# A change to a kernel

A Trainium2 kernel in Tile. Each change is traced through the code before it is run; then its result is given, and at the end why.

## The inputs

From the reference program:

~~~python
D_MODEL = 1024
BATCH = 1
SEQ = 1024
DEPTH = 2
N_CONV_LAYERS = DEPTH // 2
N_ATTN_LAYERS = DEPTH - N_CONV_LAYERS
N_HEADS = 8
HEAD_DIM = D_MODEL // (2 * N_HEADS)
V_HEAD_DIM = 2 * HEAD_DIM
CONV_WIDTH = 31
FFN_CONV_WIDTH = 3
D_FF = ((8 * D_MODEL // 3 + 255) // 256) * 256
N_BUCKETS = 32
MAX_DISTANCE = 128
MAX_EXACT = N_BUCKETS // 2
Q_BLOCK = 128
EPS = 1e-6
kernel_name = "yoco_conformer_diffattn_hybrid"
_drawn_inputs = setup_inputs
def setup_inputs(seed: int = 0) -> dict:
    key = jax.random.key(seed)
    ks = jax.random.split(key, 25)
    f32 = jnp.float32
    def nrm(k, shape, s):
        return jax.random.normal(k, shape, f32) * s
    D, F, H, A, Bn = D_MODEL, D_FF, N_HEADS, N_CONV_LAYERS, N_ATTN_LAYERS
    return {
        "x": nrm(ks[0], (BATCH, SEQ, D), 1.0),
        "c": nrm(ks[1], (BATCH, D), 1.0),
        "mod_w": nrm(ks[2], (DEPTH, D, 6 * D), D ** -0.5),
        "mod_b": nrm(ks[3], (DEPTH, 6 * D), 0.02),
        "norm_g": 1.0 + nrm(ks[4], (DEPTH, 4, D), 0.05),
        "cm_w1": nrm(ks[5], (A, D, 2 * D), D ** -0.5),
        "cm_b1": nrm(ks[6], (A, 2 * D), 0.02),
        "cm_dw": nrm(ks[7], (A, CONV_WIDTH, D), CONV_WIDTH ** -0.5),
        "cm_dwb": nrm(ks[8], (A, D), 0.02),
        "cm_ln_g": 1.0 + nrm(ks[9], (A, D), 0.05),
        "cm_ln_b": nrm(ks[10], (A, D), 0.02),
        "cm_w2": nrm(ks[11], (A, D, D), D ** -0.5),
        "cm_b2": nrm(ks[12], (A, D), 0.02),
        "kv_norm_g": 1.0 + nrm(ks[13], (D,), 0.05),
        "w_k": nrm(ks[14], (D, H * 2 * HEAD_DIM), D ** -0.5),
        "w_v": nrm(ks[15], (D, H * V_HEAD_DIM), D ** -0.5),
        "w_q": nrm(ks[16], (Bn, D, H * 2 * HEAD_DIM), D ** -0.5),
        "lam": nrm(ks[17], (Bn, 4, HEAD_DIM), 0.1),
        "subln_g": 1.0 + nrm(ks[18], (Bn, V_HEAD_DIM), 0.05),
        "w_o": nrm(ks[19], (Bn, H * V_HEAD_DIM, D), (H * V_HEAD_DIM) ** -0.5),
        "rel_bias": nrm(ks[20], (N_BUCKETS, H), 0.5),
        "ffn_w_in": nrm(ks[21], (DEPTH, D, 2 * F), D ** -0.5),
        "ffn_dw": nrm(ks[22], (DEPTH, FFN_CONV_WIDTH, 2 * F), FFN_CONV_WIDTH ** -0.5),
        "ffn_dwb": nrm(ks[23], (DEPTH, 2 * F), 0.02),
        "ffn_w_out": nrm(ks[24], (DEPTH, F, D), F ** -0.5),
    }
def setup_inputs(seed=0):
    import zlib
    import numpy as np
    out = dict(_drawn_inputs(seed))
    spreads = {}
    factors = {'cm_b1': 4.677, 'cm_ln_b': 3.483, 'lam': 3.822, 'ffn_dwb': 3.51}
    for name, (base, spread) in spreads.items():
        noise = np.random.default_rng([zlib.crc32(name.encode()), seed]).standard_normal(out[name].shape)
        drawn = base * np.exp(spread * noise) if base else spread * noise
        out[name] = __import__('jax').numpy.asarray(drawn.astype(out[name].dtype))
    for name, factor in factors.items():
        out[name] = (out[name] * factor).astype(out[name].dtype)
    return out
~~~

## The kernel

This version passes the check below. Parts that the changes do not touch are left out, as marked.

~~~python
import itertools
import math
from contextlib import ExitStack
import numpy as np
import concourse.bass as bass
import concourse.tile as tile
from concourse import mybir
from concourse.masks import make_identity
from concourse._compat import with_exitstack
F32 = mybir.dt.float32
F32R = mybir.dt.float32r
I32 = mybir.dt.int32
# ... lines 13 to 15 left out
P = 128
S = 1024
D = 1024
KC = D // P
NT = 4
HALF = 512
NH = 8
HD = 64
F = 2816
FC = F // P
CW = 31
HIST = CW - 1
EPS = 1e-6
LINIT = 0.8 - 0.6 * math.exp(-0.3)
NEG = -1e30
NRAW = 3
NW = 2
NS2 = 3
NHT = 8
NDG = 2
NXT = 2
NTAP = 3
NSG = 1
TA, TB = 7, 0
P1, P2, P3, P4 = 1, 1, 0.7, 1
BPOS = [6]
BMID = 4
GPOS = 2
XB = 0
SQA, SQB = 0, 8
NCB, CBE = 44, 60
MB = 10
AE, BE = 52, 52
FBN, WOP = 54, 6
ZB0 = 2
GW = 384
PARTS = [(0, 8), (8, 16), (16, 22)]
PARTS_LAST = [(0, 6), (6, 12), (12, 18), (18, 22)]
COLS = {}
NCOL0 = 2 * 6 * 8 + 2 * 4 * 8
_n = 0
for _name, _w in [("modb", 2 * 6 * 8), ("normg", 2 * 4 * 8), ("kvg", 8), ("b1", 16), ("dw", CW * 8),
                  ("dwb", 8), ("lng", 8), ("lnb", 8), ("fdw", 2 * 3 * 44), ("fdwb", 2 * 44), ("subg", 1)]:
# ... lines 59 to 65 stand in the diff
QS = 10
TOK = (1, 6, 2, 5, 3, 7, 4)
BANK = {1: 0, 2: 0, 6: 1, 5: 2, 3: 2, 7: 3, 4: 3}
OPEN = (1, 6, 5, 7)
BSRC = {1: (0, 0), 2: (0, 1), 3: (1, 1)}
TSRC = {5: (0, 0), 4: (0, 1), 7: (1, 0), 6: (1, 1)}
ASRC = {1: 0, 7: 1, 2: 2, 4: 3, 5: 4, 6: 5, 3: 6}
def interleave(main, *others):
    state = [[g, n, a, b, 0] for g, n, a, b in others]
    step = 0
    for _ in main:
        step += 1
        for st in state:
            g, n, a, b, done = st
            want = n if step >= b else int(n * max(0, step - a) / (b - a))
            while st[4] < want:
                if next(g, "end") == "end":
                    st[4] = 10 ** 9
                else:
                    st[4] += 1
    for st in state:
        for _ in st[0]:
            pass
def drain(g):
    for _ in g:
        pass
@with_exitstack
def trunk(ctx: ExitStack, tc: tile.TileContext, x, mw, cols, grow, w1, w2, wk, wv, wq, wo, win, wout, relb, onehot, lamr, out):
    nc = tc.nc
    V, A, G, T = nc.vector, nc.scalar, nc.gpsimd, nc.tensor
    dma = nc.sync.dma_start
    PSUM = bass.MemoryType.PSUM
    cst = ctx.enter_context(tc.tile_pool(name="cst", bufs=1))
    dr = ctx.enter_context(tc.tile_pool(name="dr", bufs=1, space=bass.MemoryType.DRAM))
    hT = ctx.enter_context(tc.tile_pool(name="hT", bufs=NHT))
    front = ExitStack()
    fc = front.enter_context(tc.tile_pool(name="fc", bufs=1))
    wp = front.enter_context(tc.tile_pool(name="wp", bufs=NW))
    big = front.enter_context(tc.tile_pool(name="big", bufs=1))
    pu = front.enter_context(tc.tile_pool(name="pu", bufs=2, space=PSUM))
    py = front.enter_context(tc.tile_pool(name="py", bufs=4, space=PSUM))
    pm = front.enter_context(tc.tile_pool(name="pm", bufs=2, space=PSUM))
    uid = [0]
    def nm(s):
        uid[0] += 1
        return f"{s}_{uid[0]}"
# ... lines 112 to 118 left out
        return pool.tile([P, 512], F32, tag=tag, name=nm(name or "P" + tag))
# ... lines 120 to 122 left out
    G.memset(ones, 1.0)
    crow = fc.tile([P, D], F32, name="crow")
    dma(out=crow, in_=grow[1].broadcast_to([P, D]))
    sv0 = cst.tile([P, NCOL0], F32, name="sv0")
    dma(out=sv0, in_=cols[:, 0:NCOL0])
# ... lines 128 to 149 left out
    def wsplit(src, mk=None):
        raw = wp.tile([P, 1024], F32, tag="raw", bufs=NRAW, name=nm("raw"))
        dma(out=raw, in_=src)
        plan["debt"] += plan["pool"]
        e = V
        if plan["debt"] >= 1.0:
            plan["debt"] -= 1.0
            e = G
        if mk is not None:
# ... lines 159 to 172 left out
    def hpair():
        return hT.tile([P, 512], F32R, tag="h", name=nm("hT")), hT.tile([P, 512], F32R, tag="l", name=nm("hT"))
# ... lines 175 to 185 left out
    def tokmm(act, wsrc, nh, evac, rows_in_turn=False, post=None):
# ... lines 187 to 196 left out
        if rows_in_turn:
            ws = [wsplit(wsrc(nh, pr)) for pr in range(n // 2)]
            for t in range(NT):
# ... lines 200 to 202 left out
                if post is not None:
# ... lines 204 to 206 left out
        for pr in range(n // 2):
            w = wsplit(wsrc(nh, pr))
            for f in (2 * pr, 2 * pr + 1):
# ... lines 210 to 214 left out
        if post is not None:
# ... lines 216 to 222 left out
    ALL = slice(0, D)
    def halfcols(nh):
        return slice(nh * 512, (nh + 1) * 512)
# ... lines 226 to 231 left out
    def transposing(xn, res, *outs, keep=None):
        for k in range(KC):
            ps = pbank(pm, "m")
            for t in range(NT):
                T.transpose(ps[:, t * P:(t + 1) * P], xn[t][:, k * P:(k + 1) * P], ident)
            for r, (mk, scale, shift) in zip(res, outs):
                hf = s2('hf')
                if shift is None:
                    A.activation(hf, ps, AF.Copy, scale=scale[:, k:k + 1])
                else:
                    A.activation(hf, ps, AF.Identity, bias=shift[:, k:k + 1], scale=scale[:, k:k + 1])
                if keep is not None:
                    dma(out=keep[k // 2][:, (k % 2) * 512:(k % 2 + 1) * 512], in_=hf)
                hi, lo = mk()
                V.tensor_copy(hi, hf)
                V.tensor_tensor(out=lo, in0=hf, in1=hi.bitcast(F32), op=ALU.subtract)
                r.append((hi, lo))
            yield
    def transposed(xn, mk, scale, shift):
        res = []
        drain(transposing(xn, [res], (mk, scale, shift)))
# ... lines 253 to 264 left out
    def load_late(y, src):
        xt = s4()
        G.tensor_copy(xt[0:1, 0:1], y[0:1, 0:1])
        dma(out=xt, in_=src)
# ... lines 269 to 288 left out
        dma(out=raw, in_=mw[l, v, k])
# ... lines 290 to 301 left out
    def mod_scale(l, v, g, r):
        yield from mod_col(l, v, r)
        mod_gain(l, g, r)
    def gate_row(l, v, g, r, gdr=None):
        m = sm(8)
        yield from mod_col(l, v, m)
        V.tensor_tensor(out=m, in0=m, in1=col("normg", (l * 4 + g) * 8, 8), op=ALU.mult)
        if gdr is None:
            gdr = dr.tile([1, D], F32, name=nm("gdr"))
        dma(out=gdr[0].rearrange("(k p) -> p k", p=P), in_=m)
        if r is not None:
# ... lines 313 to 317 left out
    def chain(*gs):
        for g in gs:
            yield from g
    xd = [[dr.tile([P, D], F32, name=f"xd{i}_{t}") for t in range(2 * NT)] for i in range(3)]
    def ffn(l, half, hT, y, gn, ss2, parts=PARTS, last=None):
        def wsrc(part):
            return lambda nh, pr: wout[l, nh, (part[0] // 2) + pr]
        for ip, part in enumerate(parts):
# ... lines 326 to 352 left out
            for nh in range(2):
                def evac(t, nh, ps):
                    sl = slice(nh * 512, (nh + 1) * 512)
# ... lines 356 to 359 left out
                def post(t, nh):
                    gated(y, t, nh, gn, ss2, G if last and nh == 1 else None)
# ... lines 362 to 364 left out
                yield from tokmm(gts, wsrc(part), nh, evac, last is not None and nh == 1 and end, post if end else None)
# ... lines 366 to 374 left out
    def glu(cv, half, c, psa, psg):
# ... lines 376 to 378 left out
        if half == 0:
            G.memset(u[:, 0:HIST], 0.0)
# ... lines 381 to 386 left out
    def conv(cv, c, u, res, csum, ntap, pool, tag):
# ... lines 388 to 402 left out
        if c == 1:
            G.tensor_tensor(out=csum, in0=res[0], in1=acc, op=ALU.add)
        elif c > 1:
            G.tensor_tensor(out=csum, in0=csum, in1=acc, op=ALU.add)
        yield
    def lnorm_stats(cs_, csum, npool, out):
# ... lines 409 to 411 left out
        for k in range(KC):
            V.scalar_tensor_tensor(out=cs_[k], in0=psm, scalar=-1.0 / D, in1=cs_[k], op0=ALU.mult, op1=ALU.add)
            if k < npool:
                sq = csum if k == 0 else s2()
                A.activation(sq, cs_[k], AF.Square)
                if k > 0:
                    G.tensor_tensor(out=csum, in0=csum, in1=sq, op=ALU.add)
# ... lines 419 to 431 left out
    def lnorm_silu(cs_, y, mk, res, pool=()):
        for k in range(KC):
            (G if k in pool else V).tensor_tensor(out=cs_[k], in0=cs_[k], in1=y, op=ALU.mult)
# ... lines 435 to 441 left out
    s_m0, sh_m0, s_f0, sh_f0, s_m1, sh_m1, s_f1, sh_f1 = [c8(f"mod{n}") for n in range(8)]
# ... lines 443 to 457 left out
    cv_open = ExitStack()
    cv = cv_open.enter_context(tc.tile_pool(name="cv", bufs=1))
# ... lines 460 to 472 left out
    trA = transposing(load_x(0), [hTs[0]], (hpair, s_m0, sh_m0))
# ... lines 474 to 497 left out
    for c in range(KC):
# ... lines 499 to 503 left out
        if mm is not None:
            nxt.append(glu(cv, 0, c + 2, *mm))
        drain(g)
        if c == XB:
            drain(transposing(load_x(1), [hTs[1]], (gpair, s_m0, sh_m0)))
# ... lines 509 to 512 left out
    dma(out=b2, in_=grow[0].broadcast_to([P, D]))
    def w2_half(half, zs, between=(), also=iter(())):
# ... lines 515 to 520 left out
        for nh in range(2):
            for _ in tokmm(zs, lambda nh, pr: w2[nh, pr], nh, evac, post=post):
# ... lines 523 to 531 left out
    drain(lnorm_silu(cA, rA[0], hpair, zA, (2, 5, 7)))
# ... lines 533 to 536 left out
    hA = transposed(xn, hpair, s_f0, sh_f0)
    cB, rB = [], []
    sumB = cv.tile([P, 512], F32, tag='csum', name='sumB')
    def conv_b():
        for c in range(KC):
            yield from conv(cv, c, us[c], cB, sumB, TB, pm, "m")
        yield from lnorm_stats(cB, sumB, SQB, rB)
    yA, ssA = ytiles("yf"), sm(8)
    f = ffn(0, 0, hA, yA, gn_f0, ssA)
# ... lines 546 to 549 left out
    xnA = residual(yA, ssA, 0, lambda t: xd[0][t], lambda t: xd[1][t])
    qd = [[dr.tile([P, 2, 512], F32, name=f"qd{h}_{half}") for half in range(2)] for h in range(NH)]
    kd = [dr.tile([P, 2, S], F32, name=f"kd{h}") for h in range(NH)]
    vd = [dr.tile([NT, P, 2, D], F32, name=f"vd{half}") for half in range(2)]
    od = [[dr.tile([P, 512], F32, name=f"od{h}_{half}") for half in range(2)] for h in range(NH)]
    rbt = cst.tile([P, NH], F32, name="rbt")
    G.memset(rbt, 0.0)
    G.memset(rbt[32:64, :], NEG)
    dma(out=rbt[0:32, :], in_=relb)
    zcol = cst.tile([P, 1], F32, name="zcol")
    G.memset(zcol, 0.0)
    gd = []
    def strips():
        oh = s4()
        dma(out=oh[:, 0:GW], in_=onehot)
        for h in range(NH):
# ... lines 566 to 568 left out
            T.matmul(ps[:, 0:GW], lhsT=lh[:, 0:P], rhs=oh[:, 0:GW], start=True, stop=True)
            st = s2()
            V.tensor_copy(st[:, 0:GW], ps[:, 0:GW])
            V.tensor_scalar(st[:, 0:GW], st[:, 0:GW], st[:, 0:1], None, op0=ALU.subtract)
            g = dr.tile([P * GW], F32, name=f"gd{h}")
            dma(out=g.rearrange("(p w) -> p w", w=GW), in_=st[:, 0:GW])
            gd.append(g)
            yield
    def qkv(half, hq, hkv, also_q=iter(()), also_v=iter(())):
        def stored(ps, scale, dst):
            hl = big.tile([P, 1024], F32R, tag="yf", bufs=4, name=nm("hl"))
            hi, lo = hl[:, 0:512], hl[:, 512:1024]
            if scale is None:
                A.copy(hi, ps)
                V.tensor_tensor(out=lo, in0=ps, in1=hi.bitcast(F32), op=ALU.subtract)
            else:
                A.activation(hi, ps, AF.Copy, scale=scale)
                V.scalar_tensor_tensor(out=lo, in0=ps, scalar=scale, in1=hi.bitcast(F32), op0=ALU.mult, op1=ALU.subtract)
            dma(out=dst, in_=hl.bitcast(F32).rearrange("p (l t) -> p l t", l=2))
        for h in range(NH):
            next(also_q, None)
            ps = pbank(pu, "u")
            featmm(ps, [wsplit(wq[h])], hq)
            stored(ps, 0.125, qd[h][half])
        for h in range(NH):
            ps = pbank(pu, "u")
            featmm(ps, [wsplit(wk[h])], hkv)
            stored(ps, None, kd[h][:, :, half * 512:(half + 1) * 512])
        def evac(t, nh, ps):
            sl = slice(nh * 512, (nh + 1) * 512)
            stored(ps, None, vd[half][t][:, :, sl])
        for nh in range(2):
            for _ in tokmm(hkv, lambda nh, pr: wv[nh, pr], nh, evac):
                next(also_v, None)
        drain(also_v)
    def two_heads(xn):
        res = [], []
        return transposing(xn, res, (hpair, s_m1, sh_m1), (gpair, col("kvg", 0, 8), None)), *res
    trA, hqA, hkvA = two_heads(xnA)
    hB_in = w2_half(1, zB, also=trA)
    cv_open.close()
    plan['pool'] = P2
    hB = []
    qkv(0, hqA, hkvA, strips(), transposing(hB_in, [hB], (hpair, s_f0, sh_f0)))
    lmt = s4()
    dma(out=lmt[:, 0:256], in_=lamr.broadcast_to([P, 256]))
# ... lines 615 to 624 left out
    def attn(at, half, ssq):
        nkb_all = (half + 1) * NT
        pend = []
        for h in range(NH):
            K = at.tile([P, 2, 512], F32R, tag="K", name=nm("K"))
            Vh = [at.tile([P, NT, P], F32R, tag=f"V{hl}", name=nm("V")) for hl in range(2)]
            BT = at.tile([P, 256], F32, tag="BT", name=nm("BT"))
            for hl in range(2):
                dma(out=K.bitcast(F32)[hl * 64:(hl + 1) * 64], in_=kd[h][:, hl, 0:512].rearrange("(c d) t -> d c t", c=2))
                dma(out=Vh[hl].bitcast(F32), in_=vd[0][:, :, hl, h * P:(h + 1) * P].rearrange("k p e -> p k e"))
            skew = gd[h][P - 1:P - 1 + P * (GW - 1)].rearrange("(p w) -> p w", w=GW - 1)
            dma(out=BT, in_=skew[:, 0:256])
            for pr in range(2):
                at_a = []
                Q = at.tile([P, 2, 2, 256], F32R, tag="Q", name=nm("Q"))
                for hl in range(2):
                    for dup in range(2):
                        dma(out=Q.bitcast(F32)[dup * 64:(dup + 1) * 64, :, hl, :],
                            in_=qd[h][half][:, hl, pr * 256:(pr + 1) * 256].rearrange("(c d) t -> d c t", c=2))
                for tq in range(2):
                    if tq == 1 and pend:
                        pend.pop()()
                    tl = 2 * pr + tq
# ... lines 648 to 659 left out
                    for c in range(2):
# ... lines 661 to 663 left out
                        for a, b in segs:
                            ps = pbank(pm, "m", "Psc")
                            for hl in range(2):
                                T.matmul(ps[:, 0:b - a], lhsT=Q[:, c, hl, tq * P:(tq + 1) * P], rhs=K[:, c, a:b],
# ... lines 668 to 692 left out
                nkb = half * NT + 2 * pr + 2
                po = pbank(pm, "m", "Pav")
                for g0 in range(0, nkb, 4):
                    g1 = min(g0 + 4, nkb)
                    ah = at.tile([P, 4, 256], F32R, tag="ah", name=nm("ah"))
                    al = at.tile([P, 4, 256], F32R, tag="al", name=nm("al"))
                    for tq in range(2):
                        ge = min(g1, nkb - 1 + tq)
                        n = ge - g0
                        sl = slice(tq * P, (tq + 1) * P)
# ... lines 703 to 708 left out
                        if ge < g1:
                            G.memset(ah.bitcast(F32)[:, n:n + 1, sl], 0.0)
                            G.memset(al.bitcast(F32)[:, n:n + 1, sl], 0.0)
# ... lines 712 to 716 left out
                o = at.tile([P, 256], F32, tag='o', name=nm('o'))
                A.copy(o, po[:, 0:256])
                dma(out=od[h][half][:, pr * 256:(pr + 1) * 256], in_=o)
                sq = at.tile([P, 256], F32, tag='sq', name=nm('sq'))
                A.activation(sq, po[:, 0:256], AF.Square)
                def sums(h=h, pr=pr, sq=sq):
                    pq = pbank(pm, "m", "Psq")
                    for t in range(2):
                        T.matmul(pq[:, t:t + 1], lhsT=sq[:, t * P:(t + 1) * P], rhs=ones[:, 0:1], start=True, stop=True,
                                 skip_group_check=True)
                    i = h * NT + 2 * pr
                    V.tensor_copy(ssq[:, i:i + 2], pq[:, 0:2])
                pend.append(sums)
                yield
        for p in pend:
            p()
    NAT = NH * 6
    def wo_norm(ssq):
        V.tensor_scalar(ssq, ssq, 1.0 / (2 * HD), EPS, op0=ALU.mult, op1=ALU.add)
        return newton(ssq, sm(NH * NT), sm(NH * NT))
    def diagonals(dg, y):
        V.tensor_tensor(out=dg.rearrange("p (t q) -> p t q", q=P), in0=ident[:, None, :].broadcast_to([P, NT, P]),
                        in1=y[:, :, None].broadcast_to([P, NT, P]), op=ALU.mult)
    def wo_pre(half, yn, mk, act):
        for h in range(NH):
            if h % 2 == 0:
                o2 = big.tile([P, 1024], F32, tag="ym", bufs=4, name=nm("o2"))
                for i in range(2):
                    dma(out=o2[:, i * 512:(i + 1) * 512], in_=od[h + i][half])
            o = o2[:, (h % 2) * 512:(h % 2 + 1) * 512]
            dg = s2("dg")
            diagonals(dg, yn[:, h * NT:(h + 1) * NT])
            ps = pbank(pm, "m")
            T.matmul(ps, lhsT=ones, rhs=dg, start=True, stop=True)
            V.scalar_tensor_tensor(out=o, in0=o, scalar=subg, in1=ps, op0=ALU.mult, op1=ALU.mult)
            hi, lo = mk()
            split(hi, lo, o)
            act.append((hi, lo))
            yield
    def wo_half(half, act, gn, also=iter(())):
        y, ss2 = ytiles("ym"), sm(8)
        def evac(t, nh, ps):
            A.copy(y[t][:, halfcols(nh)], ps)
        def post(t, nh):
            gated(y, t, nh, gn, ss2)
        for nh in range(2):
            for _ in tokmm(act, lambda nh, pr: wo[nh, pr], nh, evac, post=post):
                if nh == 1:
                    next(also, None)
                    next(also, None)
        drain(also)
# ... lines 768 to 774 stand in the diff
    def blocks(t):
        return t.rearrange("p (k two j) -> p two k j", two=2, j=P)
    def sums_t(j, u, v, st):
        dma(out=u, in_=wout[1, 0, j])
        dma(out=v, in_=wout[1, 1, j])
        yield
        u0, u1, v0, v1 = u[:, 0:512], u[:, 512:1024], v[:, 0:512], v[:, 512:1024]
        for o, a, b in ((u0, v0, u0), (v0, v1, v0), (v1, v1, u0), (u1, u1, v1)):
            G.tensor_tensor(out=o, in0=a, in1=b, op=ALU.subtract)
            yield
        st(ftd[j][0], u)
        st(ftd[j][1], v)
    def sums_s(q, x, y, s, st):
        dma(out=y, in_=win[1, q + FC])
        yield
        (x0, x1), (y0, y1) = [[blocks(t)[:, i] for i in range(2)] for t in (x, y)]
        s_ = s.rearrange("p (k j) -> p k j", j=P)
        G.tensor_tensor(out=s_, in0=y0, in1=y1, op=ALU.add)
        yield
        G.tensor_tensor(out=y0, in0=x0, in1=y0, op=ALU.subtract)
        yield
        G.tensor_tensor(out=x0, in0=s_, in1=x0, op=ALU.subtract)
        yield
        G.tensor_tensor(out=x1, in0=x1, in1=x0, op=ALU.subtract)
        st(sxd[q], x)
        st(syd[q], y)
        st(s1d[q], s)
        yield
    def front_sums(js, qs):
        def p4():
            return pre_.tile([P, 1024], F32, tag="p4", bufs=NPRE, name=nm("p4"))
        held = []
        def st(out, in_):
            held.append((out, in_))
        def flush(n):
            while len(held) > n:
                o, i = held.pop(0)
                dma(out=o, in_=i)
        for j in js:
            g = sums_t(j, p4(), p4(), st)
            next(g)
            flush(0)
            yield
            yield from g
        for q in qs:
            x = p4()
            dma(out=x, in_=win[1, q])
            g = sums_s(q, x, p4(), pre_.tile([P, 512], F32, tag="p2", bufs=NPRE // 2, name=nm("p2")), st)
            next(g)
            flush(0)
# ... lines 825 to 831 stand in the diff
    gn_m1 = grow_tile()
    plan['pool'] = P3
    f = ffn(0, 1, hB, yB, gn_f0, ssB)
    interleave(itertools.islice(f, 60), (attn(at, 0, ssqA), NAT, 0, AE),
               (chain(gate_row(1, 2, 1, gn_m1, gd_m1), mod_scale(1, 4, 2, s_f1), mod_col(1, 3, sh_f1),
                       gate_row(1, 5, 3, None, gd_f1)), 32, 0, 60), (front_sums(range(FC // 2), range(QS, FC)), 5 * (FC // 2) + 6 * (FC - QS), 0, 60))
    ynA = wo_norm(ssqA)
    actA = []
    alongside(f, wo_pre(0, ynA, gpair, actA))
# ... lines 841 to 849 stand in the diff
    ab = att.enter_context(tc.tile_pool(name="ab", bufs=1, reuse_waits="tile"))
    psc = att.enter_context(tc.tile_pool(name="psc", bufs=2, space=PSUM, reuse_waits="tile"))
    ptr = att.enter_context(tc.tile_pool(name="ptr", bufs=1, space=PSUM, reuse_waits="tile"))
    pav = att.enter_context(tc.tile_pool(name="pav", bufs=1, space=PSUM, reuse_waits="tile"))
    pf = att.enter_context(tc.tile_pool(name="pf", bufs=1, space=PSUM, reuse_waits="tile"))
# ... lines 855 to 865 stand in the diff
    def bsm(n):
        return back.tile([P, n], F32, tag=f"sm{n}", bufs=6, name=nm("sm"))
    def bank(name="P"):
        return bpool[0].tile([P, 512], F32, tag="b", bufs=8, name=nm(name))
    def bnewton(v, n):
        y, t = bsm(n), bsm(n)
        return newton(v, y, t)
    def brms(ss, n):
        V.tensor_scalar(ss, ss, 1.0 / D, EPS, op0=ALU.mult, op1=ALU.add)
        return bnewton(ss, n)
    bplan = {"pool": 0.0, "debt": 0.0}
    def eng():
        bplan["debt"] += bplan["pool"]
        if bplan["debt"] >= 1.0:
            bplan["debt"] -= 1.0
            return G
        return V
    def split_by(hi, lo, src, e):
        A.copy(hi, src)
        e.tensor_tensor(out=lo, in0=src, in1=hi.bitcast(F32), op=ALU.subtract)
    def loaded(src, mk, e=None):
        r = b2k("raw")
        dma(out=r, in_=src)
        pr = mk()
        split_by(*pr, r, e or eng())
        return pr
    def bsquare(src, acc):
        junk = back.tile([P, 1024], mybir.dt.bfloat16, tag="s", bufs=NSS, name=nm("junk"))
        A.activation(junk[:, 0:src.shape[1]], src, AF.Square, accum_out=acc)
    H = {p: [] for p in range(1, 8)}
    H[1], H[2] = hA[0::2], hA[1::2]
    v4 = lambda t: t.rearrange("p (k j) -> p k j", j=P)
    fdx = [dr.tile([P, D], F32, name=f"fdx{q}") for q in range(FC)]
    class First:
        def __init__(self):
            self.u, self.pairs, self.raws = 0, {}, {}
        def load(self, q):
            if q < FC:
                x = b4k("rx")
                dma(out=x, in_=win[1, q])
                self.raws[q] = x
        def prep(self, q, e=None):
            if q >= FC:
                return
            x = self.raws[q]
            for i in range(2):
                hi, lo = wpair()
                src = blocks(x)[:, i]
                split_by(v4(hi), v4(lo), src, e or G)
                self.pairs[q, i] = hi, lo
# ... lines 916 to 922 stand in the diff
            if q >= FC:
                return
            if i == 0:
                self.ps, self.x = mk(), b4k("X")
            hi, lo = self.pairs.pop((q, i))
            ps = self.ps
            for j in range(4):
                ah, al = H[1 + i][j]
                w, v = hi[:, j * P:(j + 1) * P], lo[:, j * P:(j + 1) * P]
                T.matmul(ps, lhsT=w, rhs=ah, start=(i == 0 and j == 0), stop=False, skip_group_check=True)
                T.matmul(ps, lhsT=w, rhs=al, start=False, stop=False, skip_group_check=True)
                T.matmul(ps, lhsT=v, rhs=ah, start=False, stop=(j == 3), skip_group_check=True)
            A.copy(self.x[:, (1 - i) * 512:(2 - i) * 512], ps)
            if i == 1:
                store(fdx[q], self.x)
    first = First()
    bg = []
    waiting = []
    now = [None]
    def store(out, in_, steps=1):
        if now[0] is None:
            dma(out=out, in_=in_)
        else:
            waiting.append((now[0] + steps, out, in_))
    def stores(step):
        now[0] = step
        due = [w for w in waiting if step is None or w[0] <= step]
        waiting[:] = [w for w in waiting if step is not None and w[0] > step]
        for _, o, i in due:
            dma(out=o, in_=i)
    def tick(n=1):
        for _ in range(n):
            while bg and next(bg[0], "end") == "end":
                bg.pop(0)
    NTL = NH * NT
# ... lines 958 to 983 stand in the diff
            for half in range(2):
                dma(out=Vh[hl].bitcast(F32)[:, half * NT:(half + 1) * NT, :],
                    in_=vd[half][:, :, hl, h * P:(h + 1) * P].rearrange("k p e -> p k e"))
        VV[h] = Vh
    def scores(i, c):
        h, tl = divmod(i, NT)
        n = (NT + tl + 1) * P
        K, Q = KQ[h]
        ps = psc.tile([P, 1024], F32, tag="sc", name=nm("Psc"))
        for a, b in ((0, 512), (512, max(n, 768))):
            for hl in range(2):
                T.matmul(ps[:, a:b], lhsT=Q[c][:, hl * 512 + tl * P:hl * 512 + (tl + 1) * P], rhs=K[c][:, a:b],
                         start=(hl == 0), stop=(hl == 1))
        SC[i, c] = ps
    def maxima(i):
        h, tl = divmod(i, NT)
        n = (NT + tl + 1) * P
        mx = bsm(2)
        for c in range(2):
            p = ab.tile([P, 1024], F32, tag=f"p{c}", bufs=4 - 2 * c, name=nm("p"))
            V.tensor_tensor_reduce(out=p[:, 0:n], in0=SC.pop((i, c))[:, 0:n], in1=BW[h % 2][:, 1024 - n:1024], scale=-1.0,
                                   scalar=3e38, op0=ALU.add, op1=ALU.min, accum_out=mx[:, c:c + 1])
            PT[i, c] = p
        MX[i] = mx, bsm(1)
    def exps(i):
        n = (NT + i % NT + 1) * P
        mx, r1 = MX[i]
        for c in range(2):
            p = PT[i, c]
            A.activation(p[:, 0:n], p[:, 0:n], AF.Exp, bias=mx[:, c:c + 1], scale=-1.0,
                         accum_out=r0[:, i:i + 1] if c == 0 else r1)
    def difference(i):
        n = (NT + i % NT + 1) * P
        mx, r1 = MX.pop(i)
        V.reciprocal(r1, r1)
        V.scalar_tensor_tensor(out=r1, in0=r0[:, i:i + 1], scalar=neglam, in1=r1, op0=ALU.mult, op1=ALU.mult)
        p, p1 = PT[i, 0], PT.pop((i, 1))
        V.scalar_tensor_tensor(out=p[:, 0:n], in0=p1[:, 0:n], scalar=r1, in1=p[:, 0:n], op0=ALU.mult, op1=ALU.add)
    def turned(i):
        h, tl = divmod(i, NT)
        pr, tq = divmod(tl, 2)
        ah, al = AV[pr]
        nb = NT + tl + 1
        pt = ptr.tile([P, 1024], F32, tag="tr", name=nm("Ptr"))
        p = PT.pop((i, 0))
        for kb in range(nb):
            T.transpose(pt[:, kb * P:(kb + 1) * P], p[:, kb * P:(kb + 1) * P], ident)
        A.copy(ah[:, 0:nb, tq * P:(tq + 1) * P], v4(pt[:, 0:nb * P]))
        TR[i] = pt
    def turned_lo(i):
        h, tl = divmod(i, NT)
        pr, tq = divmod(tl, 2)
        nb = NT + tl + 1
        ah, al = AV[pr]
        sl = slice(tq * P, (tq + 1) * P)
        V.tensor_tensor(out=al[:, 0:nb, sl], in0=v4(TR.pop(i)[:, 0:nb * P]), in1=ah.bitcast(F32)[:, 0:nb, sl], op=ALU.subtract)
    def values(h, pr):
        ah, al = AV[pr]
        nkb = NT + 2 * pr + 2
        po = pav.tile([P, 512], F32, tag="av", name=nm("Pav"))
        Vh = VV[h]
        for kb in range(nkb):
            T.matmul(po[:, 0:256], lhsT=Vh[0][:, kb, :], rhs=ah[:, kb, :], start=(kb == 0), stop=False, skip_group_check=True)
            T.matmul(po[:, 0:256], lhsT=Vh[0][:, kb, :], rhs=al[:, kb, :], start=False, stop=False, skip_group_check=True)
# ... lines 1048 to 1054 stand in the diff
    def squares(po, sq):
        for t in range(2):
            T.matmul(po[:, 256 + t:257 + t], lhsT=sq[:, t * P:(t + 1) * P], rhs=ones[:, 0:1], start=True, stop=True,
                     skip_group_check=True)
    def fbank():
        return pf.tile([P, 512], F32, tag="f", name=nm("Pf"))
    def more(i):
        if i < 4 or i > 32 or i % 2 == 1:
            one_more(fbank)
        tick(2)
    def one_more(mk):
        first.unit(mk)
        if first.u % 2 == 0:
            q = first.u // 2
            if q < FC:
                first.load(q + 1)
                first.prep(q)
# ... lines 1072 to 1078 stand in the diff
    first.load(1)
    first.prep(0)
    bg.append(first.sums(0))
    pairs = {}
    for i in range(NTL + 5):
        if i % NT == 1 and i // NT + 1 < NH:
            load_kq(i // NT + 1)
        if i % NT == 0 and i < NTL:
            load_v(i // NT)
        stores(i)
        if i < NTL:
            maxima(i)
        if 0 <= i - 2 < NTL:
            turned(i - 2)
        if i < NTL:
            exps(i)
        if i + 1 < NTL:
            scores(i + 1, 0)
            scores(i + 1, 1)
        t = i - 3
        if i % 2 == 0 and 0 <= t < NTL:
            pairs[t] = values(t // NT, (t % NT) // 2)
        if t - 1 in pairs:
            squares(*pairs[t - 1])
        more(i)
        if 0 <= i - 2 < NTL:
            turned_lo(i - 2)
        if 0 <= i - 1 < NTL:
            difference(i - 1)
        if t - 1 in pairs:
            V.tensor_copy(ss[:, t - 2:t], pairs.pop(t - 1)[0][:, 256:258])
    stores(None)
    v = bsm(NTL)
    V.scalar_tensor_tensor(out=v, in0=r0, scalar=2.0 * HD * EPS, in1=r0, op0=ALU.mult, op1=ALU.mult)
    V.tensor_tensor(out=v, in0=ss, in1=v, op=ALU.add)
# ... lines 1114 to 1119 stand in the diff
    def row_pair(src):
        res = []
        for nh in range(2):
            t = w2k("gn")
            dma(out=t, in_=src[:, nh * 512:(nh + 1) * 512].broadcast_to([P, 512]))
            res.append(t)
        return res
    def bresidual(y, ts, ss2, n2, xin, xout, norm=True):
        n = len(ts)
        ss = bsm(n)
        V.tensor_tensor(out=ss, in0=ss2[:, ts[0]:ts[0] + n], in1=ss2[:, n2 + ts[0]:n2 + ts[0] + n], op=ALU.add)
        r = brms(ss, n)
        yield
        s1 = bsm(n)
        for i, t in enumerate(ts):
            for nh in range(2):
                xt = b2k("xt")
                dma(out=xt, in_=xin(t)[:, halfcols(nh)])
                a = y[t][:, halfcols(nh)]
                V.scalar_tensor_tensor(out=a, in0=a, scalar=r[:, i:i + 1], in1=xt, op0=ALU.mult, op1=ALU.add)
                if not norm:
                    dma(out=xout(t)[:, halfcols(nh)], in_=a)
            if norm:
                dma(out=xout(t), in_=y[t])
                bsquare(y[t], s1[:, i:i + 1])
            yield
        if norm:
            r = brms(s1, n)
            for i, t in enumerate(ts):
                V.tensor_scalar(y[t], y[t], r[:, i:i + 1], None, op0=ALU.mult)
            yield
    gn = b4k("gn")
    dma(out=gn, in_=gd_m1.broadcast_to([P, D]))
    act = []
    def wo_act():
        h = len(act)
        o, dg = b2k("o"), b2k("dg")
        dma(out=o, in_=od[h][1])
        diagonals(dg, yn[:, h * NT:(h + 1) * NT])
        ps = bank("Pn")
        T.matmul(ps, lhsT=ones, rhs=dg, start=True, stop=True)
        V.scalar_tensor_tensor(out=o, in0=o, scalar=subs, in1=ps, op0=ALU.mult, op1=ALU.mult)
        act.append(opair())
        split_by(*act[-1], o, V)
    y, ss2 = [b4k("y") for _ in range(NT)], bsm(8)
    def wo_weights(nh, pr):
        raw = b4k("wo")
        dma(out=raw, in_=wo[nh, pr])
        res = [wpair(), wpair()]
        for i in range(2):
            split_by(*res[i], raw[:, i * 512:(i + 1) * 512], G if i else V)
# ... lines 1171 to 1185 left out
    for nh in range(2):
        ps = [bank("Py") for _ in range(NT)]
        for pr in range(4 if nh == 0 else 2):
            w = wo_weights(nh, pr)
            for f in range(2):
                if len(act) < NH:
                    wo_act()
                for t in range(NT):
                    wo_mm(ps, t, 2 * pr + f, w[f])
# ... lines 1195 to 1197 left out
                wo_post(t, nh, ps)
    w = [wo_weights(1, pr) for pr in (2, 3)]
    for t in range(NT):
        for f in range(4, NH):
            wo_mm(ps, t, f, w[f // 2 - 2][f % 2])
        wo_post(t, 1, ps)
        tick(1)
    for _ in range(2):
        one_more(bank)
    for ts in ((0, 1), (2, 3)):
        one_more(bank)
        one_more(bank)
        drain(bresidual(y, ts, ss2, NT, lambda t: xd[1][NT + t], lambda t: xd[2][NT + t]))
    def bsub(o, a, b, e=None):
        (e or V).tensor_tensor(out=o, in0=a, in1=b, op=ALU.subtract)
    for kp in range(4):
        z = b4k("Z")
        dma(out=z, in_=hfd[kp])
        z1, z2 = z[:, 0:512], z[:, 512:1024]
        zz = [b2k("zz"), b2k("zz")]
        for two in range(2):
            k = 2 * kp + two
            ps = bank("Pt")
            for t in range(NT):
                T.transpose(ps[:, t * P:(t + 1) * P], y[t][:, k * P:(k + 1) * P], ident)
            A.activation(zz[two], ps, AF.Identity, bias=sh_f1[:, k:k + 1], scale=s_f1[:, k:k + 1])
        def put(i, src):
            pr = opair()
            split_by(*pr, src, V)
            H[i].append(pr)
        bsub(z1, zz[0], z1)
        bsub(zz[0], zz[1], zz[0])
        put(3, zz[1])
        bsub(zz[1], zz[1], z1)
        put(6, zz[1])
        bsub(z2, z2, zz[1])
        put(5, z1)
        put(7, zz[0])
        put(4, z2)
        for _ in range(3):
            one_more(bank)
        tick(2)
    while first.u < 2 * FC:
# ... lines 1241 to 1246 stand in the diff
        dma(out=dst[0][:, 0:512], in_=g0[:, 0:512])
        dma(out=dst[1], in_=g1)
        a, b = b2k("S"), b2k("S")
        G.tensor_tensor(out=a, in0=g0[:, 512:1024], in1=g1[:, 512:1024], op=ALU.add)
        yield
        bsub(b, a, g0[:, 0:512], G)
        yield
        bsub(g0[:, 512:1024], g0[:, 0:512], g0[:, 512:1024], G)
        dma(out=dst[0][:, 512:1024], in_=g0[:, 512:1024])
        yield
        c = b2k("S")
        bsub(c, g1[:, 0:512], b, G)
        for i, t in enumerate((a, b, c)):
            dma(out=dst[2 + i], in_=t)
    G0 = {}
    def ffn_done(q, X, Y):
        ts = []
        for ch, src in ((q, X), (q + FC, Y)):
            w = [col("fdw", (3 + j) * 44 + ch) for j in range(3)]
            t = b4k("tap")
            A.activation(t, src, AF.Identity, bias=col("fdwb", 44 + ch), scale=w[2])
            yield
            V.scalar_tensor_tensor(out=t[:, 1:], in0=src[:, 0:1023], scalar=w[1], in1=t[:, 1:], op0=ALU.mult, op1=ALU.add)
            yield
            V.scalar_tensor_tensor(out=t[:, 2:], in0=src[:, 0:1022], scalar=w[0], in1=t[:, 2:], op0=ALU.mult, op1=ALU.add)
            yield
            ts.append(t)
        tg, tv = ts
        A.activation(tg, tg, AF.Silu)
        yield
        V.tensor_tensor(out=tv, in0=tg, in1=tv, op=ALU.mult)
        yield
        if q % 2 == 0:
            G0[q] = tv
        else:
            yield from prep_s(G0.pop(q - 1), tv, fad[q // 2])
    steps = [(q + d, p) for q in range(FC + 1) for d, p in ((0, 6), (-1, 4), (0, 5), (0, 7), (0, 3)) if 0 <= q + d < FC]
    srcs, prs, outs, banks = {}, {}, {}, {}
    made = 0
    def fprep(q, p):
        if p == 6:
            X, Y, S = b4k("sx"), b4k("sy"), b2k("S1")
            dma(out=X, in_=sxd[q])
            dma(out=S, in_=s1d[q])
            dma(out=Y, in_=syd[q])
            srcs[q] = {6: blocks(X)[:, 0], 3: blocks(X)[:, 1], 7: blocks(Y)[:, 0], 4: blocks(Y)[:, 1], 5: v4(S)}
            x = b4k("X")
# ... lines 1294 to 1298 left out
    for at_, (q, p) in enumerate(steps):
# ... lines 1300 to 1303 left out
        X, Y = outs[q]
        if p == 6:
            banks[q, 0] = bank("Pf")
            Y = outs[q][1] = b4k("Y")
# ... lines 1308 to 1338 left out
    def pre(t, nh):
# ... lines 1340 to 1343 left out
    def fin(t, nh):
        bg.append(pre(t, nh))
# ... lines 1346 to 1371 left out
    def tevac(p, t, ps):
        o, a, f = EV[p]
        if a is None:
# ... lines 1375 to 1377 left out
        if f is not None:
# ... lines 1379 to 1381 left out
    for p in TOK:
# ... lines 1383 to 1386 left out
        for j in range(jm):
            if (p, j) == (TOK[0], n - 1 - LAT):
# ... lines 1389 to 1391 left out
                y += [b4k("y") for _ in range(8)]
# ... lines 1393 to 1409 left out
def _tables():
    d = 255 - np.arange(GW)
# ... lines 1412 to 1415 left out
    oh = np.zeros((P, GW), np.float32)
    oh[bucket[d >= 0], np.arange(GW)[d >= 0]] = 1.0
# ... lines 1418 to 1422 left out
def kernel(**inputs):
    import concourse.bacc as _bacc
    from concourse.bass_utils import run_bass_kernel_spmd as _run
# ... lines 1426 to 1461 left out
    return r.results[0]["out_0_dram"].reshape(1, S, D)
~~~

## The check

Each version is built for the chip and then run in the instruction-level simulator with its race detector on. The run must end, and the outputs must be finite and agree with the reference within bounds. A version can fail by a data race, a semaphore race, a deadlock, NaN or inf, wrong values, a read of memory that it has not written, or a refusal by the build. The simulator fills memory that was never written with NaN and refuses most reads of bytes that still belong to an earlier tile. Tile gives a tile its slot at its first write; tiles of one tag take their slots in the order in which the code first writes them, while other ready work may be reordered; a deadlock over slots is found when the kernel is built.

## Change 1, to the kernel above

~~~diff
--- before.py
+++ after.py
@@ -59,7 +59,7 @@
     COLS[_name] = _n
     _n += _w
 NCOL = _n
-NWS, NSS, NQ, NHS = 12, 6, 13, 40
+NWS, NSS, NQ, NKQ, NHS = 10, 6, 6, 8, 40
 LA = 5
 LAT = 4
 NPRE = 4
@@ -768,7 +768,8 @@
         return residual(y, ss2, half, lambda t: xd[1][t], lambda t: xd[2][t])
     subg = cst.tile([P, 1], F32, name="subg")
     V.tensor_scalar(subg, col("subg"), 1.0 - LINIT, None, op0=ALU.mult)
-    at = front.enter_context(tc.tile_pool(name="at", bufs=1))
+    first_half = front.enter_context(ExitStack())
+    at = first_half.enter_context(tc.tile_pool(name="at", bufs=1))
     ftd = [[dr.tile([P, D], F32, name=f"ftd{j}_{i}") for i in range(2)] for j in range(FC // 2)]
     sxd, syd = [[dr.tile([P, D], F32, name=f"{n}{q}") for q in range(FC)] for n in ("sxd", "syd")]
     s1d = [dr.tile([P, 512], F32, name=f"s1d{q}") for q in range(FC)]
@@ -825,7 +826,7 @@
             yield
             yield from g
         flush(0)
-    pre_ = front.enter_context(tc.tile_pool(name="pre", bufs=1))
+    pre_ = first_half.enter_context(tc.tile_pool(name="pre", bufs=1))
     gd_m1, gd_f1 = [dr.tile([1, D], F32, name=f"gdrow{n}") for n in range(2)]
     yB, ssB = ytiles("yf"), sm(8)
     ssqA = at.tile([P, NH * NT], F32, tag="ssq", name="ssqA")
@@ -841,9 +842,33 @@
     xnB = residual(yB, ssB, 1, lambda t: xd[0][t], lambda t: xd[1][t])
     trB, hqB, hkvB = two_heads(xnB)
     xnA = wo_half(0, actA, gn_m1, trB)
+    first_half.close()
+    kqp = ctx.enter_context(tc.tile_pool(name="kqp", bufs=1, side="right", reuse_waits="tile"))
+    strips_ = ctx.enter_context(ExitStack())
+    bwp = strips_.enter_context(tc.tile_pool(name="bwp", bufs=1, side="right", reuse_waits="tile"))
+    KQ = {}
+    BW = [bwp.tile([P, 1024], F32, name=f"BW{i}") for i in range(2)]
+    for b in BW:
+        G.memset(b[:, 0:768], 0.0)
+    def kq_tile():
+        return kqp.tile([P, 1024], F32R, tag="kq", bufs=NKQ, name=nm("kq"))
+    def load_kq(h):
+        K = [kq_tile(), kq_tile()]
+        Q = [kq_tile(), kq_tile()]
+        for c in range(2):
+            rows = slice(c * HD, (c + 1) * HD)
+            for i in range(2):
+                dma(out=Q[c].bitcast(F32)[i * HD:(i + 1) * HD, :], in_=qd[h][1][rows].rearrange("p l t -> p (l t)"))
+                dma(out=K[c].bitcast(F32)[i * HD:(i + 1) * HD, :], in_=kd[h][rows, i, :])
+        skew = gd[h][P - 1:P - 1 + P * (GW - 1)].rearrange("(p w) -> p w", w=GW - 1)
+        dma(out=BW[h % 2][:, 768:1024], in_=skew[:, 0:256])
+        KQ[h] = K, Q
+    def then_kq(g):
+        load_kq(0)
+        yield from g
     hA = []
     hfd = [dr.tile([P, D], F32, name=f"hfd{j}") for j in range(4)]
-    qkv(1, hqB, hkvB, also_v=transposing(xnA, [hA], (hpair, s_f1, sh_f1), keep=hfd))
+    qkv(1, hqB, hkvB, also_v=then_kq(transposing(xnA, [hA], (hpair, s_f1, sh_f1), keep=hfd)))
     front.close()
     back = ctx.enter_context(tc.tile_pool(name="back", bufs=1, reuse_waits="tile"))
     att = ExitStack()
@@ -855,11 +880,21 @@
     opool, bpool = [None], [None]
     def b2k(name="s"):
         return back.tile([P, 512], F32, tag="s", bufs=NSS, name=nm(name))
+    nq = [None]
     def b4k(name="q", dt=F32):
+        if nq[0] is not None:
+            nq[0] += 1
+            if nq[0] % (NQ + NKQ) >= NQ:
+                return kqp.tile([P, 1024], dt, tag="kq", bufs=NKQ, name=nm(name))
         return back.tile([P, 1024], dt, tag="q", bufs=NQ, name=nm(name))
     def w2k(name="w", dt=F32):
         return back.tile([P, 512], dt, tag="w", bufs=NWS, name=nm(name))
+    nw = [None]
     def wpair():
+        if nw[0] is not None:
+            nw[0] += 1
+            if nw[0] % (NWS // 2 + NHT) >= NWS // 2:
+                return hpair()
         return w2k("wh", F32R), w2k("wl", F32R)
     def opair():
         return [opool[0].tile([P, 512], F32R, tag="o", bufs=NHS, name=nm("op")) for _ in range(2)]
@@ -916,7 +951,7 @@
         def sums(self, q):
             x = self.raws.pop(q)
             if q < QS:
-                yield from sums_s(q, x, b4k("ry"), b2k("S"), lambda o, i: store(o, i, 2))
+                yield from sums_s(q, x, b4k("ry"), b2k("S"), lambda o, i: store(o, i, 1))
         def unit(self, mk):
             q, i = divmod(self.u, 2)
             self.u += 1
@@ -958,26 +993,12 @@
     r0 = ab.tile([P, NTL], F32, name="r0")
     subs = back.tile([P, 1], F32, name="subs")
     V.tensor_scalar(subs, subg, math.sqrt(2.0 * HD), None, op0=ALU.mult)
-    BW = [ab.tile([P, 1024], F32, name=f"BW{i}") for i in range(2)]
-    for b in BW:
-        G.memset(b[:, 0:768], 0.0)
-    KQ, VV, SC, PT, MX, TR = {}, {}, {}, {}, {}, {}
+    VV, SC, PT, MX, TR = {}, {}, {}, {}, {}
     AV = [[ab.tile([P, 6 + 2 * pr, 256], F32R, name=f"a{k}{pr}") for k in range(2)] for pr in range(2)]
     for pr in range(2):
         for a in AV[pr]:
             G.memset(a.bitcast(F32)[:, 5 + 2 * pr, 0:P], 0.0)
     ss = ab.tile([P, NTL], F32, name="ss")
-    def load_kq(h):
-        K = [b4k("K", F32R), b4k("K", F32R)]
-        Q = [b4k("Q", F32R), b4k("Q", F32R)]
-        for c in range(2):
-            rows = slice(c * HD, (c + 1) * HD)
-            for i in range(2):
-                dma(out=Q[c].bitcast(F32)[i * HD:(i + 1) * HD, :], in_=qd[h][1][rows].rearrange("p l t -> p (l t)"))
-                dma(out=K[c].bitcast(F32)[i * HD:(i + 1) * HD, :], in_=kd[h][rows, i, :])
-        skew = gd[h][P - 1:P - 1 + P * (GW - 1)].rearrange("(p w) -> p w", w=GW - 1)
-        dma(out=BW[h % 2][:, 768:1024], in_=skew[:, 0:256])
-        KQ[h] = K, Q
     def load_v(h):
         Vh = [ab.tile([P, 8, P], F32R, tag=f"V{hl}", bufs=2, name=nm("V")) for hl in range(2)]
         for hl in range(2):
@@ -1048,7 +1069,7 @@
             T.matmul(po[:, 0:256], lhsT=Vh[1][:, kb, :], rhs=ah[:, kb, :], start=False, stop=(kb == nkb - 1), skip_group_check=True)
         o = b2k("o")
         A.copy(o[:, 0:256], po[:, 0:256])
-        store(od[h][1][:, pr * 256:(pr + 1) * 256], o[:, 0:256])
+        store(od[h][1][:, pr * 256:(pr + 1) * 256], o[:, 0:256], 2)
         sq = b2k("sq")
         A.activation(sq[:, 0:256], po[:, 0:256], AF.Square)
         return po, sq
@@ -1072,7 +1093,6 @@
                 bg.append(first.sums(q))
     inorder = tc.manual_schedule()
     inorder.__enter__()
-    load_kq(0)
     first.load(0)
     scores(0, 0)
     scores(0, 1)
@@ -1114,6 +1134,8 @@
     yn = bnewton(v, NTL)
     inorder.__exit__(None, None, None)
     att.close()
+    strips_.close()
+    nq[0] = NQ - 1
     opool[0] = ctx.enter_context(tc.tile_pool(name="op", bufs=1, reuse_waits="tile"))
     bpool[0] = ctx.enter_context(tc.tile_pool(name="bp", bufs=1, space=PSUM, reuse_waits="tile"))
     bplan["pool"] = 0.4
@@ -1241,6 +1263,7 @@
         one_more(bank)
     while bg:
         tick()
+    nw[0] = -1
     fad = [[dr.tile([P, D], F32, name=f"fad{j}_{i}") for i in range(2)]
            + [dr.tile([P, 512], F32, name=f"fad{j}_{i}") for i in range(2, 5)] for j in range(FC // 2)]
     def prep_s(g0, g1, dst):
~~~

### Trace

1. The diff, hunk by hunk.
- Constants: `NWS` 12 to 10, `NQ` 13 to 6, new `NKQ` = 8.
- Pools `at` and `pre` move into `first_half`, closed after `wo_half(0, ...)`.
- New right-side pools `kqp` (tag "kq", 8 slots of [128,1024]) and `bwp` (two `BW`). `load_kq` moves up, and `load_kq(0)` runs inside `qkv(1)` through `then_kq`.
- `b4k` alternates between tags "q" and "kq" once `nq[0]` is set. `wpair` alternates between tag "w" and `hT` tags "h"/"l" once `nw[0]` is set.
- `First.sums` stores after 1 step, not 2. The `od` store comes after 2 steps, not 1.
- The old `BW`, `load_kq` and the call `load_kq(0)` go.
- `strips_.close()` and `nq[0] = NQ - 1` follow `att.close()`. `nw[0] = -1` follows the `while bg: tick()` that comes after `while first.u < 2 * FC`.

2. Does `load_kq(0)` read DRAM before it is written? In `qkv(1)` both `for h in range(NH)` loops come before the first `next(also_v, None)`. They store `qd[h][1]` and `kd[h][:, :, 512:1024]`, so these writes are traced before the reads. Columns 0:512 of `kd` come from `qkv(0)`, and `gd[0]` from `strips()`. Tile draws the read-after-write waits from that trace order. `then_kq` yields nothing of its own, and `drain(also_v)` finishes `hA`.

3. `BW`: `G.memset(b[:, 0:768], 0.0)` writes SBUF from GpSimd, which is legal. `BW[0][:, 768:1024]` is filled by `load_kq(0)` and `BW[1]` by `load_kq(1)` at i=1, before `maxima(4)`. The last reader, `maxima(31)`, precedes `strips_.close()`. The removed block held only these memsets and DMAs, and all of them are reissued.

4. Pool order. `first_half` is entered on `front`, so it is the newest part of it. `ssqA` lives in `at` and is last read by `wo_norm(ssqA)`, before the close; `newton` writes into `sm` tiles. On the right side `bwp` opens after `kqp` and closes before it.

5. Space per partition, front phase: `kqp` 32 KiB plus `bwp` 8 KiB is 40 KiB added. Freed from `pre`: "p4" 16 KiB and "p2" 4 KiB. Freed from `at`, printed tags only: K 4, V 4, BT 1, Q 4, ah 4, al 4, o 1, sq 1, ssq 0.125, which is about 23 KiB. That is about 43 KiB freed against 40 added.
Attention phase: before, q 52 + w 24 + BW 8 = 84 KiB. After, q 24 + kq 32 + w 20 + BW 8 = 84 KiB. After attention the figure is 76 KiB both ways.

6. Tag "kq" in attention, 8 slots, 4 per head. `load_kq(2)` at i=5 needs head 0's tiles. Their last reader is `scores(3, 1)`, traced at i=2. `load_kq(7)` at i=25 needs head 5's, last read by `scores(23, 1)` at i=22. Each releasing matmul is earlier in the code than the load.

7. Tag "q" in attention, 6 slots, holding rx, X and ry. `first.unit` runs at i=0,1,2,3,5,7,... A unit with even u before the increment allocates X; the next one triggers `load`, `prep` and `sums`.
- Start: rx0, rx1; ry0 at i=0 after X0. `sums_s` has five yields and `tick(2)` runs per step, so `st` of sums(0) runs at i=2 and the stores go out at `stores(3)`.
- i=1: rx2 is the fifth tile. i=2: X1 is the sixth. X0 was stored at `stores(2)`.
- i=2, second tick finishes segment 5 of sums(0) at the first tick, then starts sums(1): ry1 is tile 7 and needs a free slot. X0, stored at the start of i=2, is free; rx0 is not until `stores(3)`.

8. Correction to step 7: segments 1-2 run at i=0, 3-4 at i=1, with `st` in segment 5 at i=2, as stated. The open question is which slot ry1 gets. Slots come from a free pool, so X0's serves. Live at that point: rx0, rx1, ry0, rx2, X1, ry1, which is 6 of 6.
- i=3: `stores(3)` frees rx0 and ry0; rx3 is loaded. Live: rx1, ry1, rx2, X1, rx3. Sums(1) runs segments 2-3.
- i=4: X1 is stored, segments 4-5 run, stores are due at 5.
- i=5: rx1 and ry1 are freed, X2 is written, sums(2) starts with ry2. Live: rx2, rx3, X2, ry2.
- i=7: rx4 is loaded; sums(2) called `st` at i=7, so rx2 and ry2 still live. With X2, rx3, rx4 and ry3 from the second tick, that is 6, and X2's store is due only at 8. It fits exactly.
- i=8 frees rx2, ry2, X2. The period is 4 steps, so i=11, 15 repeat the peak of 6. With the old 2-step delay, ry1 and rx3 would make 7 at i=3; the change to 1 closes that.

9. Tag "s", 6 slots, with `o` held 2 steps. At i=4: `o`, `sq`, and S1 (freed at 5). At i=6 `stores(6)` frees the earlier `o` before `values` writes a new one. Each `sq` is read by `squares` one step later. The peak is about `o`, `sq` and two S tiles, under 6. The last `values` runs at i=34, due 36, and i reaches 36; `stores(None)` flushes the rest before `wo_act` reads `od[h][1]`.

10. Tag "w", 10 slots. `prep(q)` takes 4 tiles after the unit that popped the last pair of q-1, so at most 8 overlap. In the `wo` part up to 4 prepared tiles stay live beside 4 from `wo_weights`. Later `w = [wo_weights(1, pr) for pr in (2, 3)]` holds 8 tiles at once, since t=0 reads f=4..7.

11. Are prepared pairs held then? Units in attention: i=0..3 give 4, odd i from 5 to 31 give 14, and i=33..36 give 4, so u=22. That triggers `prep(11)`: 4 tiles live at the end of attention. Lines 1171-1185 and 1195-1197 are left out and may call `one_more`. If u is even at that line, 4 + 8 = 12 tiles are live, which equals the old `NWS` = 12. If u is odd, 2 + 8 = 10.

12. Follow the even case with 10 slots. The four prepared tiles are released by `one_more(bank)` matmuls, traced after the `wo_mm` loop. The eight `wo` tiles: f=4,5,6 take six slots; the f=7 pair waits. Every f pair is read for t=0..3. Outside `manual_schedule`, ready work may be reordered. The `first.unit` matmuls for pair (q,0) need `bank` and `H[1]` only, and their copy needs `b4k("X")`. Tag "b" has 8 slots, 4 held by the nh=1 `ps`. These matmuls can run ahead and free two slots. The t=1..3 matmuls for f=4 can also run, as they write other banks, and free that pair. No cycle follows from the printed lines.

13. Mixed `b4k`. The counter runs 6..13 to "kq", then 14..19 (mod 14 gives 0..5) to "q". Sizes match at 4 KiB, and `b4k` already mixed F32 and F32R under one tag. Total slots are 14 against 13, but long-lived tiles are split by count: `gn` goes to "kq" (6), the four `y` to "kq" (7..10). That leaves 3 "kq" slots for runs of 8 short-lived tiles. `wo` raws release after their splits. In the `kp` loop `z`, rx and X are released by nearby work. The calls of `fprep` that take its sources are among the lines left out between 1294 and 1409, so the counts cannot be formed.

14. Mixed `wpair`: counts 0..4 mod 13 use "w" (5 pairs), 5..12 use `hpair` (8 pairs). `hA` holds all 8 "h"/"l" slots. Its printed readers are the `H[1 + i]` matmuls in `unit`, finished by `while first.u < 2 * FC`, before `nw[0] = -1`. The printed `steps` use p in 3..7 only. Shape [128,512] and F32R match.

15. Weighing. No fault is certain from the printed lines. The possible fault is a slot deadlock at build: tag "q" at exactly 6 of 6 (step 8), tag "w" at step 12, and the split tags of step 13. The riskiest new access is the early read of `kd[0]` and `qd[0][1]`, closed by `next(also_v, None)` standing after both store loops. The forecast is a pass, with deadlock the main alternative.

Verdict before the run: it passes the check (chance of passing: 62 in 100).

### Result

The version passed the check.

## Why change 1 passed

A near version deadlocked:

~~~text
DeadlockException: Deadlock detected!
Tile ry_2508_13312 (needed by I-13314, InstDMACopy from kernel.py::789) is waiting for a slot of tag 'q' of pool 'back' (bufs=5); all of that tag's slots are held by X_2507_13297, rx_2464_13146, rx_2467_13158, rx_2494_13255, ry_2482_13207.
If the tiles on a line above must be live at the same time, raise bufs= for their tag or give some of them another tag.
  line 1476, in kernel: with tile.TileContext(nc) as tc:
~~~

From that version to this one:

~~~diff
--- before.py
+++ after.py
@@ -60,5 +60,5 @@
     _n += _w
 NCOL = _n
-NWS, NSS, NQ, NKQ, NHS = 12, 6, 5, 8, 40
+NWS, NSS, NQ, NKQ, NHS = 10, 6, 6, 8, 40
 LA = 5
 LAT = 4
@@ -890,5 +890,10 @@
     def w2k(name="w", dt=F32):
         return back.tile([P, 512], dt, tag="w", bufs=NWS, name=nm(name))
+    nw = [None]
     def wpair():
+        if nw[0] is not None:
+            nw[0] += 1
+            if nw[0] % (NWS // 2 + NHT) >= NWS // 2:
+                return hpair()
         return w2k("wh", F32R), w2k("wl", F32R)
     def opair():
@@ -947,5 +952,5 @@
             x = self.raws.pop(q)
             if q < QS:
-                yield from sums_s(q, x, b4k("ry"), b2k("S"), lambda o, i: store(o, i, 2))
+                yield from sums_s(q, x, b4k("ry"), b2k("S"), lambda o, i: store(o, i, 1))
         def unit(self, mk):
             q, i = divmod(self.u, 2)
@@ -1259,4 +1264,5 @@
     while bg:
         tick()
+    nw[0] = -1
     fad = [[dr.tile([P, D], F32, name=f"fad{j}_{i}") for i in range(2)]
            + [dr.tile([P, 512], F32, name=f"fad{j}_{i}") for i in range(2, 5)] for j in range(FC // 2)]
~~~

The tightest place is tag "q" in the attention loop under `tc.manual_schedule()`. The rule comes from the message: tiles of a tag that must be live together need as many slots. rx and ry stay held until `stores(i)` issues their DMAs, a step after `st`.

Recounted from the code, at i=2 `one_more` writes X1, the first tick ends `sums(0)`'s work, and the second starts `sums(1)` with `b4k("ry")`. Live are rx0, rx1, rx2, ry0, X1 and ry1: six. The near version had `NQ` = 5. Its message shows one ry waiting while three rx, one X and one ry hold all five slots. The counter of `nm` fixes the moment: `rx_2464` and `rx_2467` have the two `Psc` tiles of `scores(0, 0)` and `scores(0, 1)` between them, so they are rx0 and rx1, and `X_2507` directly precedes `ry_2508`, as X1 precedes ry1 at i=2. The stores that free rx0 and ry0 come later in the code. That deadlock was found while building, so nothing reached a chip.

`NQ` = 6 covers this peak and the second, at i=7. `store(o, i, 1)` frees rx0 and ry0 at `stores(3)`, before rx3 loads. With delay 2 and six slots, rx3 would be a seventh live tile (not run). With `NQ` = 5 and delay 1, ry1 would still find no slot (not run). The pass is a simulator result and settles nothing about the chip.

The trace in hindsight. The forecast was right. Step 8 decided it: its six live tiles at i=2 match the near version's five holders plus the waiting ry. Step 8 is false in "i=11, 15 repeat the peak of 6": `bg` drains at i=10, so i=11 holds four (rx4, X3, rx5, ry4) and i=15 four (rx5, X4, rx6, ry5). Steps 11 to 13 rested on left-out lines, step 12 also on a guess about reordering, and step 4 on the unprinted `sm` and `newton`. The pass settles, for this build, the slot doubts on tag "w" and on the split "q"/"kq" tags.

To carry over. When a change shrinks a tag's `bufs` in a loop under `tc.manual_schedule()` whose stores are deferred by steps, count the live tiles of that tag step by step through the first trips, where the peak stood here. Recount whenever the slot number or the store delay moves.
